# A change to a kernel

A Trainium2 kernel in raw Bass for eight cores. Each change is traced through the code before it is run; then its result is given, and at the end why.

## The inputs

From the reference program:

~~~python
D_MODEL = 2048
BATCH = 32
SEQ = 256
DEPTH = 2
DEC_BATCH = 2
DEC_SEQ = 1024
GRID_W = 64
D_MIX = D_MODEL
D_A = D_MIX // 2
D_B = D_MIX // 4
D_C = D_MIX - D_A - D_B
LRU_BLOCKS = 8
LRU_BW = D_A // LRU_BLOCKS
LRU_C = 8.0
CONV_A_W = 4
FNET_GROUPS = 4
FNET_GW = D_B // FNET_GROUPS
CONV_C_W = 31
D_IN = 2 * D_A + D_B + 2 * D_C
D_FF = ((8 * D_MODEL + 3 * 256 - 1) // (3 * 256)) * 256
N_MOD = 6
EPS = 1e-6
def setup_inputs(seed: int = 0) -> dict:
    key = jax.random.key(seed)
    ks = jax.random.split(key, 32)
    f32 = jnp.float32
    def nrm(k, shape, scale):
        return jax.random.normal(k, shape, f32) * scale
    a0 = jax.random.uniform(ks[12], (DEPTH, 2, D_A), f32, minval=0.9, maxval=0.999)
    return {
        "x_prompt": nrm(ks[0], (BATCH, SEQ, D_MODEL), 1.0),
        "x_sample": nrm(ks[1], (DEC_BATCH, DEC_SEQ, D_MODEL), 1.0),
        "c": nrm(ks[2], (DEC_BATCH, D_MODEL), 1.0),
        "state_lru": nrm(ks[3], (DEC_BATCH, DEPTH, 2, D_A), 1.0),
        "c_ctx": nrm(ks[4], (D_MODEL,), 1.0),
        "w_mod": nrm(ks[5], (DEPTH, D_MODEL, N_MOD * D_MODEL), 0.5 * D_MODEL ** -0.5),
        "b_mod": nrm(ks[6], (DEPTH, N_MOD * D_MODEL), 0.02),
        "norm_mix": 1.0 + nrm(ks[7], (DEPTH, D_MODEL), 0.02),
        "norm_ffn": 1.0 + nrm(ks[8], (DEPTH, D_MODEL), 0.02),
        "w_in": nrm(ks[9], (DEPTH, D_MODEL, D_IN), D_MODEL ** -0.5),
        "conv_a_w": nrm(ks[10], (DEPTH, CONV_A_W, D_A), CONV_A_W ** -0.5),
        "conv_a_b": nrm(ks[11], (DEPTH, D_A), 0.02),
        "lru_wa": nrm(ks[13], (DEPTH, 2, LRU_BLOCKS, LRU_BW, LRU_BW), LRU_BW ** -0.5),
        "lru_ba": nrm(ks[14], (DEPTH, 2, D_A), 0.02),
        "lru_wx": nrm(ks[15], (DEPTH, 2, LRU_BLOCKS, LRU_BW, LRU_BW), LRU_BW ** -0.5),
        "lru_bx": nrm(ks[16], (DEPTH, 2, D_A), 0.02),
        "lru_lam": jnp.log(a0) - jnp.log1p(-a0),
        "conv_c_w": nrm(ks[17], (DEPTH, CONV_C_W, D_C), CONV_C_W ** -0.5),
        "conv_c_b": nrm(ks[18], (DEPTH, D_C), 0.02),
        "ln_c_g": 1.0 + nrm(ks[19], (DEPTH, D_C), 0.02),
        "ln_c_b": nrm(ks[20], (DEPTH, D_C), 0.02),
        "out_norm": 1.0 + nrm(ks[21], (DEPTH, D_MIX), 0.02),
        "w_out": nrm(ks[22], (DEPTH, D_MIX, D_MODEL), D_MIX ** -0.5),
        "w_gu": nrm(ks[23], (DEPTH, D_MODEL, 2 * D_FF), D_MODEL ** -0.5),
        "w_down": nrm(ks[24], (DEPTH, D_FF, D_MODEL), D_FF ** -0.5),
        "final_norm": 1.0 + nrm(ks[25], (D_MODEL,), 0.02),
    }
~~~

## The kernel

This version passes the check below. Parts that the changes do not touch are left out, as marked.

~~~python
import math
from contextlib import ExitStack
import numpy as np
import concourse.bass as bass
import concourse.mybir as mybir
from concourse.bass_utils import run_bass_kernel_spmd
F32 = mybir.dt.float32
BF16 = mybir.dt.bfloat16
AF = mybir.ActivationFunctionType
ALU = mybir.AluOpType
D = 2048
NT = 1280
SEG = 256
NSEG = 5
L = 2
D_A, D_B, D_C = 1024, 512, 512
D_IN = 3584
D_FF = 5632
NHT = D_FF // 128
EPS = 1e-6
CH = [(0, 512), (512, 512), (1024, 256)]
CHSEG = [(0, 2), (2, 2), (4, 1)]
CJ = [0, 0, 1]
BLK = 4096
XW, MW = 21790, 10240
FTO = [0, 1, 2, 3, 4, 5, 6, 7, 8, 9, 13, 14, 15, 10, 11, 12]
PV_LAYER = [("nm", 16), ("nf", 16), ("caw", 32), ("cab", 8), ("ba", 16), ("bx", 16), ("lam", 16),
            ("ccb", 4), ("lng", 4), ("lnb", 4), ("on", 16), ("bmod", 96)]
PV_OFF = {}
# ... lines 30 to 36 left out
NPV = _o
HEAD = 3
COLS = {"out1": 3072, "inB": 2048, "dgC": 31 * 128}
def mods_after(l, at):
    k = at[0]
    if k == "start":
        return [(0, at[1])]
    if k == "A":
        return [(0, 16 + 2 * at[1] + at[2])] if l == 0 else []
    if k == "C":
        return [(0, 32 + at[1])] if l == 0 else []
    if k == "out1":
        return [(0, 36 + at[1] // 2)] if l == 0 and at[1] % 2 else []
    t = at[1]
    if l:
        return []
    if t < 4:
        return [(0, 40 + 2 * t), (0, 41 + 2 * t)]
    if t < 12:
        return [(1, 2 * (t - 4)), (1, 2 * (t - 4) + 1)]
    return [(1, 16 + t - 12)]
def ffn_nk(q):
    return 8 if q < 5 else 4
def ffn_order(q):
    ts = [q * 8 + tl for tl in range(ffn_nk(q))]
    if q == 0:
        return [(t, c) for c in range(3) for t in ts[:HEAD]] + [(t, c) for t in ts[HEAD:] for c in range(3)]
    return [(t, c) for t in ts for c in range(3)]
FFN_ALL = [tc for q in range(6) for tc in ffn_order(q)]
def plan():
    ev = []
    def use(b, few):
        ev.append((b, True, few))
        ev.append((b, False, few))
    for l in range(L):
        if l == 0:
            for i in range(16):
                for m in mods_after(0, ("start", i)):
                    use(("mod",) + m, False)
        ev.append((("inA", l, 0), True, True))
        for n in range(8):
            ev.append((("inA", l, n), False, True))
            if n < 7:
                ev.append((("inA", l, n + 1), True, True))
            for m in mods_after(l, ("A", n, 0)):
                use(("mod",) + m, True)
            use(("inB", l, n) if n < 4 else ("P", l, n - 4), True)
            for m in mods_after(l, ("A", n, 1)):
                use(("mod",) + m, True)
        for i, b in enumerate([("inC", 0), ("inC", 1), ("dgC", 0), ("inC", 2), ("dgC", 1), ("inC", 3), ("dgC", 2), ("dgC", 3)]):
            use((b[0], l, b[1]), True)
            if i % 2:
                for m in mods_after(l, ("C", i // 2)):
                    use(("mod",) + m, True)
        for q in range(8):
            use(("out1", l, q), True)
            for m in mods_after(l, ("out1", q)):
                use(("mod",) + m, True)
        for flag in (True, False):
            for r in range(2):
                ev.append((("outC", l, r), flag, True))
        for q in range(6):
            for t, c in ffn_order(q):
                if c == 0:
                    ev.append((("gu", l, t), True, False))
                if c == 2:
                    ev.append((("gu", l, t), False, False))
                    for m in mods_after(l, ("F", t)):
                        use(("mod",) + m, False)
            if q < 5:
                for r in range(4):
                    use(("down", l, q, r), False)
        for flag in (True, False):
            for r in range(2):
                ev.append((("down5", l, r), flag, False))
    return ev
def slots(ev):
    ends = {b: i for i, (b, begins, few) in enumerate(ev) if not begins}
    free = [-1] * 5
    out = {}
    for i, (b, begins, few) in enumerate(ev):
        if begins:
            s = min(range(3 if few else 5), key=lambda j: (free[j], j))
            assert free[s] < i
            free[s] = ends[b]
            out[b] = s
    return out
def ffn_of(b):
    if b[0] == "mod":
        return 0 if b[1] or b[2] >= 40 else None
    return b[1] if b[0] in ("gu", "down", "down5") else None
class Sig:
    def __init__(self, sem, counts):
        self.sem, self.counts, self.n, self.known = sem, counts, 0, bool(counts)
    def inc(self, *key, by=1):
        self.n += by
        self.counts[key] = self.n
        return self.sem, by
    def at(self, *key):
        return self.sem, self.counts[key] if self.known else self.counts.get(key, 1)
SIGNALS = [
    "pv", "cv", "h0", "mk", "dsm", "id", "post", *("xin%d" % i for i in range(16)), *("w%d" % i for i in range(5)),
    "lw0", "lw1", "yout", "xst",
    "init", "scv", "mod", "modv", "amod", "lrup", "lrupd", "scth", "xpos",
    "sq", "cs", "rsq", "rec", "dgr", "bc", "rst", "nmt", "hb", "hbv",
    "xa", "xpad", "ph", "conv", "xcb", "gate", "th", "ex", "as2", "sqr", "ya", "gel", "u", "fix", "scan", "st",
    "hsum", "mA",
    "inb", "xbt", "y", "ycp", "p1", "mB",
    "incv", "tg", "glu", "vph", "cc", "vc", "vcb", "vs", "lnm", "lnq", "lnv", "ln", "mC",
# ... lines 146 to 148 left out
class Signals:
    def __init__(self, nc, es, counts):
        self.of = {n: Sig(es.enter_context(nc.semaphore("s_" + n)), counts.setdefault(n, {})) for n in SIGNALS}
    def __getitem__(self, n):
        return self.of[n]
def build_once(counts):
# ... lines 155 to 161 left out
    dr["xT"] = nc.dram_tensor("xT", [128, 16, NT], F32, kind="ExternalInput").ap()
    dr["post"] = nc.dram_tensor("post", [128, 640], F32, kind="ExternalInput").ap()
    dr["cv"] = nc.dram_tensor("cv", [128, 32], F32, kind="ExternalInput").ap()
    dr["h0"] = nc.dram_tensor("h0", [128, L * 2 * 8 * NSEG], F32, kind="ExternalInput").ap()
    dr["mask"] = nc.dram_tensor("mask", [128, 4], F32, kind="ExternalInput").ap()
    dr["pv"] = nc.dram_tensor("pv", [128, NPV], F32, kind="ExternalInput").ap()
    dr["ws"] = nc.dram_tensor("ws", [nmain, 128, BLK], F32, kind="ExternalInput").ap()
    dr["pstr"] = nc.dram_tensor("pstr", [4, 128, BLK], F32, kind="ExternalInput").ap()
    dr["id"] = nc.dram_tensor("id", [128, 128], F32, kind="ExternalInput").ap()
    dr["dsm"] = nc.dram_tensor("dsm", [128, 1280], F32, kind="ExternalInput").ap()
    dr["lruw"] = nc.dram_tensor("lruw", [L * 8, 128, 512], F32, kind="ExternalInput").ap()
    dr["yT"] = nc.dram_tensor("yT", [128, 16, NT], F32, kind="ExternalOutput").ap()
    dr["st"] = nc.dram_tensor("st", [128, L * 2 * 8 * NSEG], F32, kind="ExternalOutput").ap()
    dr["xs"] = nc.dram_tensor("xs", [128, 16, NT], F32).ap()
    with ExitStack() as es:
        def sb(name, shape, dt):
            return es.enter_context(nc.sbuf_tensor("sb_" + name, shape, dt))
# ... lines 179 to 201 left out
        ps = es.enter_context(nc.psum_tensor("ps", [128, 8, 512], F32))
        S = Signals(nc, es, counts)
        block = es.enter_context(nc.Block())
        def f32(reg, off, *shape):
            ap = reg[:, off:off + int(np.prod(shape))]
            return ap.rearrange("p (a b) -> p a b", a=shape[0], b=shape[1]) if len(shape) == 2 else ap
        def b16(reg, off, *shape):
            n = int(np.prod(shape))
            ap = reg[:, off:off + n // 2].bitcast(BF16)[:, 0:n]
            if len(shape) == 2:
                ap = ap.rearrange("p (a b) -> p a b", a=shape[0], b=shape[1])
            if len(shape) == 3:
                ap = ap.rearrange("p (a b c) -> p a b c", a=shape[0], b=shape[1], c=shape[2])
            return ap
# ... lines 216 to 235 left out
        mA, mB, mC = b16(mr, 0, 8, NT), b16(mr, 5120, 4, NT), b16(mr, 7680, 4, NT)
        MG = {"A": mA, "B": mB, "C": mC}
        GROUPS = {"A": (8, 0), "B": (4, 8), "C": (4, 12)}
# ... lines 239 to 242 left out
        def pvc(name, l, col):
            return pv[:, PV_OFF[(name, l)] + col:PV_OFF[(name, l)] + col + 1]
        def pvs(name, l, n):
            return pv[:, PV_OFF[(name, l)]:PV_OFF[(name, l)] + n]
        def modc(l, i, kt, j):
            return modv[:, l, i * 16 + kt, j:j + 1]
        def wblk(b, k):
            s, n = slot_of[b], COLS.get(b[0], BLK)
            ap = wr[:, s, 0:n] if s < 3 else b16(mr, 6144 + 2048 * (s - 3), BLK)[:, 0:n]
            return ap.rearrange("p (k n) -> p k n", k=k, n=n // k)
        def landed(b):
            return S["w%d" % slot_of[b]].at(*b)
# ... lines 255 to 279 left out
        def _(sp):
# ... lines 281 to 287 left out
            for l in range(L):
                src = dr["xT"] if l == 0 else dr["xs"]
                sp.wait_ge(*S["mA"].at(l, 7))
                if l:
                    sp.wait_ge(*S["xst"].at(15, 2))
# ... lines 293 to 340 left out
        def _(pe):
            RINGS = {"main": [0, 1, 2], "gate": [3, 4, 5, 6], "four": [0, 1, 2, 3], "b4": [4], "b5": [5], "b6": [6],
                     "seven": [0, 1, 2, 3, 4, 5, 6]}
            def take(ring, key, release):
                i = ring_at.get(ring, 0)
                ring_at[ring] = i + 1
                bk = RINGS[ring][i % len(RINGS[ring])]
                if owner[bk] is not None:
                    pe.wait_ge(*owner[bk])
                owner[bk] = release
                bank_of[key] = bk
                return bk
            def group(bank, W, pairs, col=0):
                out = ps[:, bank, col:col + W]
                for i, (lt, rh) in enumerate(pairs):
                    ins = pe.matmul(out, lt, rh, start=(i == 0), stop=(i == len(pairs) - 1))
                return ins
            def dense(bank, W, t0, bv, col, rhs, nk):
                return group(bank, W, [(bv[:, kt, col:col + 128], rhs[:, kt, t0:t0 + W]) for kt in range(nk)])
            def mods(l, *at):
                for ml, b in mods_after(l, at):
                    bv = wblk(("mod", ml, b), 16)
                    pe.wait_ge(*landed(("mod", ml, b)))
                    if (ml, b) == (0, 16):
                        pe.wait_ge(*S["modv"].at(0, 0, 1))
                    if (ml, b) == (0, 32):
                        pe.wait_ge(*S["modv"].at(0, 2, 1))
                    if (ml, b) == (0, 40):
                        pe.wait_ge(*S["modv"].at(0, 1, 1))
                    if (ml, b) == (1, 0):
                        pe.wait_ge(*S["modv"].at(0, 3, 1))
                    for tl in range(2):
                        ft = 2 * b + tl
                        group(7, 2, [(bv[:, kt, tl * 128:(tl + 1) * 128], scv[:, kt * 2:kt * 2 + 2])
                                     for kt in range(16)], col=2 * ft).then_inc(*S["mod"].inc(ml, ft))
            def tok_sums(bk, col, src, first, last):
                nb = src.shape[1] // 128
                for i in range(nb):
                    ins = pe.matmul(ps[:, bk, col + 2 * i:col + 2 * i + 2], src[:, i * 128:(i + 1) * 128], ones[:, 0:2],
                                    start=first and i == 0, stop=last and i == nb - 1)
                return ins
            def norm_sums(tag, c, i):
                W = CH[c][1]
                if i == 0:
                    last = ("nm", "nf").index(tag[0]) if tag[0] != "fn" else None
                    take(("b4", "b5", "b6")[c], (tag, c),
                         S["fin"].at(15, c) if last is None else S["nmt"].at(tag[1], last, c, 15))
                pe.wait_ge(*S["sq"].at(tag, i, c))
                tok_sums(bank_of[(tag, c)], 0, sqb[:, (3 * i + c if tag == ("nm", 0) else i) % 2, 0:W], i == 0, i == 15).then_inc(*S["cs"].inc(tag, i, c))
            def spread(tag, c, bk):
                W = CH[c][1]
                pe.wait_ge(*S["dgr"].at(tag, c))
                pe.matmul(ps[:, bk, 0:W], onesf[:], dg[:, 0:W], start=True, stop=True).then_inc(*S["bc"].inc(tag, c))
            def norm_spread(tag, c):
                spread(tag, c, bank_of[(tag, c)])
            def group_spread(tag, c):
                spread(tag, c, take("b6", ("bc", tag, c), S["rst"].at(tag, c)))
            def group_sums(l, g, i):
                tag, nt = (g, l), GROUPS[g][0]
                if i == 0:
                    take("b4" if g == "B" else "b5", tag, S["rsq"].at(tag))
                pe.wait_ge(*S["sq"].at(tag, i))
                tok_sums(bank_of[tag], 0, sq2[:, i % 2, :], i == 0, i == nt - 1).then_inc(*S["cs"].inc(tag, i))
            def ln_sums(l, j, c):
                t0, W = CH[c]
                if j == 0 and c == 0:
                    take("b4", ("ln", l), S["lnv"].at(l))
                bk = bank_of[("ln", l)]
                pe.wait_ge(*S["vcb"].at(l, j, c))
                tok_sums(bk, t0 // 64, sqb[:, 0, 0:W], j == 0 and c == 0, False)
                pe.wait_ge(*S["sq"].at(("L", l), j, c))
                tok_sums(bk, 20 + t0 // 64, sqb[:, 1, 0:W], False, j == 3 and c == 2).then_inc(*S["vs"].inc(l, j, c))
            def c_sums(l, j, c):
                t0, W = CH[c]
                tag = ("C", l)
                if j == 0 and c == 0:
                    take("b5", tag, S["rsq"].at(tag))
                pe.wait_ge(*S["sq"].at(tag, j, c))
                tok_sums(bank_of[tag], t0 // 64, sqb[:, (3 * j + c) % 2, 0:W], j == 0 and c == 0,
                         j == 3 and c == 2).then_inc(*S["cs"].inc(tag, j, c))
            def xa(l, n, c):
                b = ("inA", l, n)
                t0, W = CH[c]
                if c == 0:
                    pe.wait_ge(*landed(b))
                if n == 0:
                    pe.wait_ge(*S["hb"].at(l, 0, c, 15))
                    if l == 0:
                        pe.wait_ge(*S["hbv"].at(c, 9))
                bk = take("main", ("xa", l, n, c), S["xpad"].at(l, n, c))
                dense(bk, W, t0, wblk(b, 16), 0, hb, 16).then_inc(*S["xa"].inc(l, n, c))
            def gates(l, n, p):
                lw = lruwb[:, n % 2, :].rearrange("p (g j) -> p g j", g=4, j=128)
                d, c = p // 3, p % 3
                t0, W = CH[c]
                if p == 0:
                    pe.wait_ge(*S["lw%d" % (n % 2)].at(l, n))
                    pe.wait_ge(*S["xcb"].at(l, n))
                for g in range(2):
                    bk = take("gate", ("gate", l, n, p, g), S["th"].at(l, n, p, g))
                    group(bk, W, [(lw[:, 2 * g + d, :], xcb[:, t0:t0 + W])]).then_inc(*S["gate"].inc(l, n, p, g))
            def ya(l, n, c):
                t0, W = CH[c]
                bk = take("main" if n else "gate", ("ya", l, n, c), S["gel"].at(l, n, c))
                dense(bk, W, t0, wblk(("inA", l, n), 16), 128, hb, 16).then_inc(*S["ya"].inc(l, n, c))
            def y_dft(l, tile, parts):
                for s in parts:
                    for st in (2 * s, 2 * s + 1):
                        if st in (0, 4, 8):
                            pe.wait_ge(*S["xbt"].at(l, tile, st // 4))
                        if st % 2 == 0:
                            bk = take("gate", ("y", l, tile, s), S["ycp"].at(l, tile, s))
                        ins = group(bk, 256, [(xbT[:, tile % 2, st * 128:(st + 1) * 128], ccsc)], col=256 * (st % 2))
                    ins.then_inc(*S["y"].inc(l, tile, s))
            def in_b(l, tile, c):
                t0, W = CH[c]
                b = ("inB", l, tile)
                if c == 0:
                    pe.wait_ge(*landed(b))
                bk = take("main", ("inb", l, tile, c), S["xbt"].at(l, tile, c))
                dense(bk, W, t0, wblk(b, 16), 0, hb, 16).then_inc(*S["inb"].inc(l, tile, c))
            def p_dft(l, h, tile):
                Y = Ys[tile]
# ... lines 464 to 475 left out
                group(bk, 256, pairs).then_inc(*S["p1"].inc(l, h, tile))
            def fill(l, n):
                for k in range(4):
                    if k == 0 and 1 <= n <= 4:
                        y_dft(l, n - 1, range(4))
                    if n < 4 and k < 3:
                        in_b(l, n, k)
                    if n >= 4:
                        p_dft(l, n - 4, k)
                    if k == 0 and 1 <= n <= 4:
                        y_dft(l, n - 1, [4])
                if n == 7:
                    for k in range(4):
                        p_dft(l, 4, k)
            def stage_ab(l):
                for c in range(3):
                    xa(l, 0, c)
                    ya(l, 0, c)
                for n in range(8):
                    for c in range(3):
                        gates(l, n, 2 * c)
                        gates(l, n, 2 * c + 1)
                        if n:
                            ya(l, n, c)
                        else:
                            xa(l, 1, c)
                    for c in range(3):
                        if 0 < n < 7:
                            xa(l, n + 1, c)
                    mods(l, "A", n, 0)
                    fill(l, n)
                    mods(l, "A", n, 1)
            def in_c(l, j):
                b = ("inC", l, j)
                bv = wblk(b, 16)
                pe.wait_ge(*landed(b))
                for c, (t0, W) in enumerate(CH):
                    for h in range(2):
                        release = S["tg"].at(l, j, c) if h else S["glu"].at(l, j, c)
                        bk = take("four", ("incv", l, j, c, h), release)
                        dense(bk, W, t0, bv, 128 * h, hb, 16).then_inc(*S["incv"].inc(l, j, c, h))
                        k = 2 * c + h
                        if j == 2 and 1 <= k <= 4:
                            group_sums(l, "B", k - 1)
                        if j == 3 and k != 4:
                            group_sums(l, "A", k + 3 - (k == 5))
            def conv_c(l, j):
# ... lines 523 to 539 left out
            def stage_c(l):
                in_c(l, 0)
                in_c(l, 1)
                mods(l, "C", 0)
                conv_c(l, 0)
                in_c(l, 2)
# ... lines 546 to 578 left out
            def tail_pass(l, kind, rhs, tag):
# ... lines 580 to 582 left out
                for c, (t0, W) in enumerate(CH):
                    for ft in range(16):
# ... lines 585 to 590 left out
                        if c or ft >= 3:
                            k = 16 * c + ft - 3
                            norm_sums(tag, k // 16, k % 16)
                        if c and ft == 9:
                            norm_spread(tag, c - 1)
                for i in range(13, 16):
                    norm_sums(tag, 2, i)
                norm_spread(tag, 2)
            def ffn(l):
                for q in range(6):
                    nk = ffn_nk(q)
                    for t, c in ffn_order(q):
                        t0, W = CH[c]
                        b = ("gu", l, t)
                        bv = wblk(b, 16)
                        if c == 0:
                            pe.wait_ge(*landed(b))
                        if t == 0:
                            pe.wait_ge(*S["hb"].at(l, 1, c, 15))
                        for h in range(2):
                            release = S["actb"].at(l, t, c) if h else S["sil"].at(l, t, c)
                            bk = take("seven", ("gu", l, t, c, h), release)
                            dense(bk, W, t0, bv, 128 * h, hb, 16).then_inc(*S["gu"].inc(l, t, c, h))
                        if c == 2:
                            mods(l, "F", t)
                    if q == 5:
                        return
                    for i in range(48):
                        r, fl, c = i // 12, i // 3 % 4, i % 3
                        t0, W = CH[c]
                        b = ("down", l, q, r)
                        if i % 12 == 0:
                            pe.wait_ge(*landed(b))
                        if i < 3:
                            pe.wait_ge(*S["actb"].at(l, q * 8 + nk - 1, c))
                        bk = take("seven", ("dn", l, q, i), S["xup"].at(l, ("F", q), i))
                        dense(bk, W, t0, wblk(b, 8), 128 * fl, actb, nk).then_inc(*S["dn"].inc(l, q, i))
            pe.wait_ge(*S["init"].at())
            pe.wait_ge(*S["scv"].at(2))
            for i in range(16):
                for c in range(3):
                    norm_sums(("nm", 0), c, i)
                if i % 2:
                    mods(0, "start", i // 2)
            for c in range(3):
                norm_spread(("nm", 0), c)
            for i in range(8, 16):
                mods(0, "start", i)
            for l in range(L):
                stage_ab(l)
# ... lines 641 to 646 left out
        def _(act):
            def square(tag, i, c, k, src):
                W = CH[c][1]
                act.activation(out=sqb[:, k % 2, 0:W], in_=src, func=AF.Square, scale=1.0).then_inc(*S["sq"].inc(tag, i, c))
            def norm_square(tag, c, i):
                t0, W = CH[c]
                if c or i >= 2:
                    pk = 16 * c + i - 2
                    act.wait_ge(*S["cs"].at(tag, pk % 16, pk // 16))
                square(tag, i, c, i, x[:, i, t0:t0 + W])
            def root(tag, c, n):
                if c is None:
                    nb, key = 10, tag
                    act.wait_ge(*(S["cs"].at(tag, n - 1, 2) if tag[0] == "C" else S["cs"].at(tag, n - 1)))
                else:
                    nb, key = CH[c][1] // 128, (tag, c)
                    act.wait_ge(*S["cs"].at(tag, n - 1, c))
                act.activation(out=rt[:, c or 0, 0:nb], in_=ps[:, bank_of[key], 0:2 * nb:2], func=AF.Sqrt,
                               scale=1.0 / (n * 128),
                               bias=cst[:, 0:1]).then_inc(*(S["rsq"].inc(tag) if c is None else S["rsq"].inc(tag, c)))
            def spread_out(tag, c, to):
                t0, W = CH[c]
                act.wait_ge(*S["bc"].at(tag, c))
                act.activation(out=to[:, t0:t0 + W], in_=ps[:, bank_of[("bc", tag, c)], 0:W], func=AF.Copy,
                               scale=1.0).then_inc(*S["rst"].inc(tag, c))
            def shift(l, which, c):
                si = 0 if which == 0 else 3
                t0, W = CH[c]
                act.wait_ge(*S["modv"].at(l, which, 1))
                for kt in range(16):
                    act.wait_ge(*S["nmt"].at(l, which, c, kt))
                    act.activation(out=hb[:, kt, t0:t0 + W], in_=tmps[kt % 4][:, 0:W], func=AF.Identity, scale=1.0,
                                   bias=modc(l, si, kt, CJ[c])).then_inc(*S["hb"].inc(l, which, c, kt))
            def lru_params(l):
                act.activation(out=lrup[:, l, 2, :], in_=pvs("lam", l, 16), func=AF.Exp,
                               scale=-1.0).then_inc(*S["lrup"].inc(l, 0))
                act.wait_ge(*S["lrup"].at(l, 0))
                act.activation(out=lrup[:, l, 2, :], in_=lrup[:, l, 2, :], func=AF.Ln, scale=1.0,
                               bias=cst[:, 1:2]).then_inc(*S["lrup"].inc(l, 1))
            def xpad_in(l, n, c):
                t0, W = CH[c]
                g0, ng = CHSEG[c]
                act.wait_ge(*S["xa"].at(l, n, c))
                act.activation(out=xpads[n % 2][:, g0:g0 + ng, 2:258],
                               in_=ps[:, bank_of[("xa", l, n, c)], 0:W].rearrange("p (a b) -> p a b", a=ng, b=SEG),
                               func=AF.Copy, scale=1.0).then_inc(*S["xpad"].inc(l, n, c))
            def xcb_in(l, n):
                act.wait_ge(*S["conv"].at(l, n, 3))
                act.activation(out=xcb, in_=xcs[n % 2], func=AF.Copy, scale=1.0).then_inc(*S["xcb"].inc(l, n))
            def tanhs(l, n, p):
                d, c = p // 3, p % 3
                t0, W = CH[c]
                for g, to in enumerate((aset[n % 2][d], uset[n % 2][d])):
                    act.wait_ge(*S["gate"].at(l, n, p, g))
                    act.activation(out=to[:, t0:t0 + W], in_=ps[:, bank_of[("gate", l, n, p, g)], 0:W], func=AF.Tanh,
                                   scale=0.5, bias=lrup[:, l, g, d * 8 + n:d * 8 + n + 1]).then_inc(
                                       *S["th"].inc(l, n, p, g))
            def gelu(l, n, c):
                t0, W = CH[c]
                act.wait_ge(*S["ya"].at(l, n, c))
                act.activation(out=Gs[n % 2][:, t0:t0 + W], in_=ps[:, bank_of[("ya", l, n, c)], 0:W],
                               func=AF.Gelu_apprx_tanh, scale=1.0).then_inc(*S["gel"].inc(l, n, c))
            def exp_a(l, n, d):
                a = aset[n % 2][d]
                act.wait_ge(*S["th"].at(l, n, 3 * d + 2, 1))
                act.activation(out=a, in_=a, func=AF.Exp, scale=lrup[:, l, 2, d * 8 + n:d * 8 + n + 1],
                               bias=lrup[:, l, 2, d * 8 + n:d * 8 + n + 1]).then_inc(*S["ex"].inc(l, n, d))
            def square_a(l, n, d):
                act.wait_ge(*S["ex"].at(l, n, d))
                if l or n:
                    pn = 8 * l + n - 1
                    act.wait_ge(*S["u"].at(pn // 8, pn % 8, d, 0))
                act.activation(out=sr[d], in_=aset[n % 2][d], func=AF.Square, scale=1.0).then_inc(*S["as2"].inc(l, n, d))
            def root_a(l, n, d):
                act.wait_ge(*S["as2"].at(l, n, d))
                act.activation(out=sr[d], in_=sr[d], func=AF.Sqrt, scale=-1.0,
                               bias=cst[:, 1:2]).then_inc(*S["sqr"].inc(l, n, d))
            def stage_ab(l):
                act.wait_ge(*S["lrupd"].at(l, 4))
                act.wait_ge(*S["hb"].at(l, 0, 2, 15))
                if l:
                    act.wait_ge(*S["xst"].at(15, 2))
                for c in range(3):
                    xpad_in(l, 0, c)
                for c in range(3):
                    gelu(l, 0, c)
                xcb_in(l, 0)
                for n in range(8):
                    for p in range(4):
                        tanhs(l, n, p)
                    if n:
                        gelu(l, n, 0)
                    tanhs(l, n, 4)
                    tanhs(l, n, 5)
                    if n:
                        gelu(l, n, 1)
                        gelu(l, n, 2)
                    exp_a(l, n, 0)
                    exp_a(l, n, 1)
                    square_a(l, n, 0)
                    square_a(l, n, 1)
                    if n < 7:
                        if n:
                            act.wait_ge(*S["mA"].at(l, n - 1))
                        for c in range(3):
                            xpad_in(l, n + 1, c)
                    root_a(l, n, 0)
                    root_a(l, n, 1)
                    if 1 <= n <= 4:
                        for s in range(5):
                            act.wait_ge(*S["y"].at(l, n - 1, s))
                            act.activation(out=Ys[n - 1][:, 2 * s:2 * s + 2, :],
                                           in_=ps[:, bank_of[("y", l, n - 1, s)], 0:512].rearrange(
# ... lines 760 to 763 left out
            def glu_gate(l, j, c):
                t0, W = CH[c]
                act.wait_ge(*S["incv"].at(l, j, c, 1))
                if j:
                    act.wait_ge(*S["glu"].at(l, j - 1, c))
                act.activation(out=T1[:, t0:t0 + W], in_=ps[:, bank_of[("incv", l, j, c, 1)], 0:W], func=AF.Tanh,
                               scale=0.5).then_inc(*S["tg"].inc(l, j, c))
            def conv_out(l, j, c):
                t0, W = CH[c]
                act.wait_ge(*S["cc"].at(l, j, c))
                act.activation(out=vcs[j][:, t0:t0 + W], in_=ps[:, bank_of[("cc", l, j, c)], 0:W], func=AF.Identity,
                               scale=0.5, bias=pvc("ccb", l, j)).then_inc(*S["vc"].inc(l, j, c))
            def group_square(l, g, i):
                tag = (g, l)
                if i >= 2:
                    act.wait_ge(*S["cs"].at(tag, i - 2))
                elif g == "A":
                    act.wait_ge(*S["cs"].at(("B", l), i + 2))
                if g == "A":
                    act.wait_ge(*S["mA"].at(l, i))
                act.activation(out=sq2[:, i % 2, :], in_=MG[g][:, i, :], func=AF.Square,
                               scale=1.0).then_inc(*S["sq"].inc(tag, i))
            def stage_c(l):
                for c in range(3):
                    glu_gate(l, 0, c)
                for c in range(3):
                    glu_gate(l, 1, c)
                act.wait_ge(*S["mA"].at(l, 7))
                for c in range(3):
                    conv_out(l, 0, c)
# ... lines 794 to 828 left out
            def ln_parts(l, j, c):
                t0, W = CH[c]
                act.wait_ge(*S["vc"].at(l, j, c))
                if j or c:
                    act.wait_ge(*S["vs"].at(l, (3 * j + c - 1) // 3, (3 * j + c - 1) % 3))
                act.activation(out=sqb[:, 0, 0:W], in_=vcs[j][:, t0:t0 + W], func=AF.Copy,
                               scale=1.0).then_inc(*S["vcb"].inc(l, j, c))
                square(("L", l), j, c, 1, vcs[j][:, t0:t0 + W])
            def stage_out(l):
# ... lines 838 to 859 left out
                for c in range(3):
                    spread_out(("C", l), c, rstd)
            def tail_pass(l, kind, tag, to):
                for c in range(3):
                    for i in range(16):
                        act.wait_ge(*S["xup"].at(l, kind, c, i))
                        norm_square(tag, c, i)
                    root(tag, c, 16)
                for c in range(3):
                    if to is not None:
                        shift(*to, c)
            def ffn(l):
                act.wait_ge(*S["hb"].at(l, 1, 2, 15))
                for k, (t, c) in enumerate(FFN_ALL):
                    t0, W = CH[c]
                    act.wait_ge(*S["gu"].at(l, t, c, 0))
                    if k >= 2:
                        act.wait_ge(*S["actb"].at(l, *FFN_ALL[k - 2]))
                    act.activation(out=th[:, k % 2, 0:W], in_=ps[:, bank_of[("gu", l, t, c, 0)], 0:W],
                                   func=AF.Silu, scale=1.0).then_inc(*S["sil"].inc(l, t, c))
# ... lines 880 to 911 left out
        def _(dve):
            spreads = None
            def recip(tag, c):
                nb = 10 if c is None else CH[c][1] // 128
                r = rt[:, 3 if tag[0] == "lrs" else (c or 0), 0:nb]
                key = (tag,) if c is None else (tag, c)
                dve.wait_ge(*S["rsq"].at(*key))
                dve.reciprocal(out=r, in_=r).then_inc(*S["rec"].inc(*key))
                dve.wait_ge(*S["rec"].at(*key))
            def diagonal(tag, c, r):
                nonlocal spreads
                nb = CH[c][1] // 128
                if spreads is not None:
                    dve.wait_ge(*spreads)
                spreads = S["bc"].at(tag, c)
                dve.tensor_tensor(out=dg[:, 0:128 * nb].rearrange("p (a b) -> p a b", a=nb, b=128),
                                  in0=ident[:].unsqueeze(1).to_broadcast([128, nb, 128]),
                                  in1=r.unsqueeze(2).to_broadcast([128, nb, 128]),
                                  op=ALU.mult).then_inc(*S["dgr"].inc(tag, c))
            def norm_prep(tag, c):
                recip(tag, c)
                diagonal(tag, c, rt[:, c, 0:CH[c][1] // 128])
            def group_prep(tag, c, row=0):
                diagonal(tag, c, rt[:, row, CH[c][0] // 128:(CH[c][0] + CH[c][1]) // 128])
            def mod_final(l, part):
                pm = ps[:, 7, 0:192].rearrange("p (f j) -> p f j", f=96, j=2)
                f0, f1 = {0: (0, 32), 2: (32, 48), 1: (48, 80), 3: (80, 96)}[part]
                dve.wait_ge(*S["mod"].at(l, {0: 31, 2: 63, 1: 79, 3: 95}[part] if l == 0 else 95))
                for j in range(2):
                    dve.tensor_tensor(out=modv[:, l, f0:f1, j], in0=pm[:, f0:f1, j],
                                      in1=pv[:, PV_OFF[("bmod", l)] + f0:PV_OFF[("bmod", l)] + f1],
                                      op=ALU.add).then_inc(*S["modv"].inc(l, part, j))
                if part >= 2:
                    return
                gname, si = (("nm", 1), ("nf", 4))[part]
                dve.wait_ge(*S["modv"].at(l, part, 1))
                for j in range(2):
                    dve.scalar_tensor_tensor(out=Amod[:, l, part, :, j], in0=modv[:, l, si * 16:(si + 1) * 16, j],
                                             scalar=1.0, in1=pvs(gname, l, 16), op0=ALU.add,
                                             op1=ALU.mult).then_inc(*S["amod"].inc(l, part, j))
            def lru_params(l):
                dve.tensor_scalar(out=lrup[:, l, 0, :], in0=pvs("ba", l, 16), scalar1=0.5, scalar2=None,
                                  op0=ALU.mult).then_inc(*S["lrupd"].inc(l, 2))
                dve.tensor_scalar(out=lrup[:, l, 1, :], in0=pvs("bx", l, 16), scalar1=0.5, scalar2=None,
                                  op0=ALU.mult).then_inc(*S["lrupd"].inc(l, 3))
                dve.wait_ge(*S["lrup"].at(l, 1))
                dve.tensor_scalar(out=lrup[:, l, 2, :], in0=lrup[:, l, 2, :], scalar1=-4.0, scalar2=None,
                                  op0=ALU.mult).then_inc(*S["lrupd"].inc(l, 4))
            def add_pos(kt, at):
                xv = x[:, kt, 0:1024].rearrange("p (a b) -> p a b", a=16, b=64)
                if kt < 8:
                    tb = post[:, kt * 16:kt * 16 + 16].unsqueeze(2).to_broadcast([128, 16, 64])
                else:
                    tb = post[:, 128 + (kt - 8) * 64:192 + (kt - 8) * 64].unsqueeze(1).to_broadcast([128, 16, 64])
                dve.wait_ge(*S["xin%d" % kt].at(at))
                dve.tensor_tensor(out=xv, in0=xv, in1=tb, op=ALU.add).then_inc(*S["xpos"].inc(at, kt))
            def norm(l, which, c):
                tag = (("nm", "nf")[which], l)
                t0, W = CH[c]
                dve.wait_ge(*S["amod"].at(l, which, 1))
                dve.wait_ge(*S["bc"].at(tag, c))
                for kt in range(16):
                    k = 16 * c + kt
                    if k >= 4:
                        dve.wait_ge(*S["hb"].at(l, which, (k - 4) // 16, (k - 4) % 16))
                    dve.scalar_tensor_tensor(out=tmps[kt % 4][:, 0:W], in0=x[:, kt, t0:t0 + W],
                                             scalar=Amod[:, l, which, kt, CJ[c]:CJ[c] + 1],
                                             in1=ps[:, bank_of[(tag, c)], 0:W],
                                             op0=ALU.mult, op1=ALU.mult).then_inc(*S["nmt"].inc(l, which, c, kt))
                    if c == 0 and kt == 3:
                        norm_prep(tag, 2)
            def scale_group(l, g, i):
                nt, g0 = GROUPS[g]
                dve.wait_ge(*S["rst"].at((g, l), 2))
                dve.scalar_tensor_tensor(out=MG[g][:, i, :], in0=MG[g][:, i, :], scalar=pvc("on", l, g0 + i),
                                         in1=rstd[:, :], op0=ALU.mult, op1=ALU.mult).then_inc(*S["msc"].inc(l, g, i))
            def update(bank, gate, l, ft, c, key):
                t0, W = CH[c]
                dve.scalar_tensor_tensor(out=x[:, ft, t0:t0 + W], in0=ps[:, bank, 0:W], scalar=modc(l, gate, ft, CJ[c]),
                                         in1=x[:, ft, t0:t0 + W], op0=ALU.mult, op1=ALU.add).then_inc(*S["xup"].inc(l, *key))
# ... lines 992 to 1038 left out
            def out_a(l, n):
                u, v = uset[n % 2]
                dve.wait_ge(*S["st"].at(l, n, 1))
                dve.tensor_tensor(out=u, in0=u, in1=v, op=ALU.add).then_inc(*S["hsum"].inc(l, n))
                dve.wait_ge(*S["hsum"].at(l, n))
                dve.wait_ge(*S["gel"].at(l, n, 2))
                dve.tensor_tensor(out=mA[:, n, :], in0=u, in1=Gs[n % 2], op=ALU.mult).then_inc(*S["mA"].inc(l, n))
            def fill(l, n):
                if n < 4:
                    for c, (t0, W) in enumerate(CH):
                        dve.wait_ge(*S["inb"].at(l, n, c))
                        dve.tensor_copy(out=xbT[:, n % 2, t0:t0 + W],
                                        in_=ps[:, bank_of[("inb", l, n, c)], 0:W]).then_inc(*S["xbt"].inc(l, n, c))
                for h in ([n - 4] if n >= 4 else []) + ([4] if n == 7 else []):
                    for tile in range(4):
                        dve.wait_ge(*S["p1"].at(l, h, tile))
                        dve.tensor_copy(out=mB[:, tile, 256 * h:256 * (h + 1)],
                                        in_=ps[:, bank_of[("p1", l, h, tile)], 0:256]).then_inc(*S["mB"].inc(l, h, tile))
            def stage_ab(l):
                conv(l, 0)
                for n in range(8):
                    if n < 7:
                        conv(l, n + 1)
                    fill(l, n)
                    lru(l, n, 0)
                    lru(l, n, 1)
                    out_a(l, n)
# ... lines 1066 to 1117 left out
            def ln_apply(l, j, h):
                if h == 0:
                    dve.wait_ge(*S["rst"].at(("mean", l), 2))
                    dve.tensor_tensor(out=vcs[j], in0=vcs[j], in1=mean, op=ALU.subtract).then_inc(*S["ln"].inc(l, j, 0))
                else:
                    dve.wait_ge(*S["ln"].at(l, j, 0))
                    dve.wait_ge(*S["rst"].at(("lrs", l), 2))
                    dve.tensor_tensor(out=vcs[j], in0=vcs[j], in1=rstd[:, :], op=ALU.mult).then_inc(*S["ln"].inc(l, j, 1))
# ... lines 1126 to 1151 left out
                    if 42 <= i <= 45:
                        scale_group(l, "C", i - 42)
            def tail_pass(l, kind, gate, tag, to):
                for c in range(3):
                    for ft in range(16):
                        dve.wait_ge(*S["tp"].at(l, kind, c, ft))
                        update(bank_of[("tp", l, kind, c, ft)], gate, l, ft, c, (kind, c, ft))
                        if c and ft == 5:
                            norm_prep(tag, c - 1)
                for c in range(3):
                    after(c, to)
            def after(c, to):
                if to is not None:
                    norm(*to, c)
                    return
                t0, W = CH[c]
                dve.wait_ge(*S["bc"].at(("fn", 0), c))
                for kt in range(16):
                    dve.scalar_tensor_tensor(out=x[:, kt, t0:t0 + W], in0=x[:, kt, t0:t0 + W], scalar=pvc("fn", 0, kt),
                                             in1=ps[:, bank_of[(("fn", 0), c)], 0:W], op0=ALU.mult,
                                             op1=ALU.mult).then_inc(*S["fin"].inc(kt, c))
                    if c == 0 and kt == 3:
                        norm_prep(("fn", 0), 2)
            def ffn(l):
                for q in range(6):
                    for t, c in ffn_order(q):
                        t0, W = CH[c]
                        if l == 0 and t == 4 and c == 0:
                            mod_final(0, 3)
                        dve.wait_ge(*S["sil"].at(l, t, c))
                        dve.wait_ge(*S["gu"].at(l, t, c, 1))
                        if q and t % 8 == 0 and c == 0:
                            dve.wait_ge(*S["dn"].at(l, q - 1, 47))
                        dve.tensor_tensor(out=actb[:, t % 8, t0:t0 + W], in0=th[:, FFN_ALL.index((t, c)) % 2, 0:W],
                                          in1=ps[:, bank_of[("gu", l, t, c, 1)], 0:W],
                                          op=ALU.mult).then_inc(*S["actb"].inc(l, t, c))
                    if q == 5:
                        if l == 0:
                            for part in range(4):
                                mod_final(1, part)
                        return
                    if q == 0:
                        dve.wait_ge(*S["modv"].at(l, 3, 1))
                    for i in range(48):
                        ft, c = i // 3, i % 3
                        dve.wait_ge(*S["dn"].at(l, q, i))
                        update(bank_of[("dn", l, q, i)], 5, l, ft, c, (("F", q), i))
            dve.memset(cst[:, 0:1], EPS)
            dve.memset(cst[:, 1:2], 1.0)
            dve.memset(cst[:, 2:3], 0.0)
            dve.memset(stout[:], 0.0)
            dve.memset(onesf[:], 1.0)
# ... lines 1204 to 1222 left out
            for c, (t0, W) in enumerate(CH):
                dve.wait_ge(*S["bc"].at(("nm", 0), c))
                for kt in range(16):
                    dve.tensor_tensor(out=x[:, kt, t0:t0 + W], in0=x[:, kt, t0:t0 + W],
                                      in1=ps[:, bank_of[(("nm", 0), c)], 0:W],
                                      op=ALU.mult).then_inc(*S["nmt"].inc(0, 0, c, kt))
            mod_final(0, 0)
            dve.wait_ge(*S["amod"].at(0, 0, 1))
            dve.wait_ge(*S["nmt"].at(0, 0, 2, 9))
# ... lines 1232 to 1246 left out
def build_program():
    counts = {}
    build_once(counts)
    return build_once(counts)
def _fm(v, ntile):
    return np.ascontiguousarray(np.asarray(v, np.float32).reshape(ntile, 128).T)
def _pos_embed():
    t = np.arange(1024)
    r = (t // 64).astype(np.float32)
    col = (t % 64).astype(np.float32)
    nf = D // 4
    omega = (1.0 / (np.float32(10000.0) ** (np.arange(nf, dtype=np.float32) / np.float32(nf)))).astype(np.float32)
    def enc(p):
        ang = (p[:, None] * omega[None, :]).astype(np.float32)
        return np.concatenate([np.sin(ang), np.cos(ang)], axis=-1)
    return np.concatenate([enc(r), enc(col)], axis=-1).astype(np.float32)
def _pos_table():
    pe = _pos_embed().reshape(16, 64, 16, 128)
    by_row = pe[:, 0, 0:8, :].transpose(2, 1, 0).reshape(128, 128)
    by_col = pe[0, :, 8:16, :].transpose(2, 1, 0).reshape(128, 512)
    return np.ascontiguousarray(np.concatenate([by_row, by_col], axis=1))
def _kblock(w, kt):
    ncols = w.shape[1]
    return w.reshape(kt, 128, ncols).transpose(1, 0, 2).reshape(128, kt * ncols)
def _dft_mats():
    def cs(n):
        k = np.arange(n, dtype=np.float64)
        ang = 2.0 * np.pi * np.outer(k, k) / n
        return np.cos(ang), np.sin(ang)
# ... lines 1276 to 1287 left out
    def pblocks(pc, pns):
        out = np.zeros((4, 128, BLK), np.float32)
        for q in range(4):
            out[q, :, 0:2048] = _kblock(pc[:, q * 256:(q + 1) * 256], 8)
            out[q, :, 2048:4096] = _kblock(pns[:, q * 256:(q + 1) * 256], 8)
        return out
# ... lines 1294 to 1299 left out
_CACHE = {}
def prepare_inputs(x_prompt, x_sample, c, state_lru, c_ctx, w_mod, b_mod, norm_mix, norm_ffn, w_in,
# ... lines 1302 to 1314 left out
    def put(name, l, arr):
        o = PV_OFF[(name, l)]
        pv[:, o:o + arr.shape[1]] = arr
# ... lines 1318 to 1385 left out
    for core in range(8):
        if core < 2:
            X = np.concatenate([x_sample[core], x_prompt[core]], axis=0)
            cv0 = c[core]
        else:
            X = np.concatenate([x_prompt[2 + 5 * (core - 2) + i] for i in range(5)], axis=0)
# ... lines 1392 to 1407 left out
def kernel(**inputs):
    f32 = np.float32
    in_maps = prepare_inputs(**inputs)
    if "nc" not in _CACHE:
        _CACHE["nc"] = build_program()
    nc = _CACHE["nc"]
    res = run_bass_kernel_spmd(nc, in_maps, core_ids=list(range(8)))
    return assemble(res.results)
def assemble(results):
# ... lines 1417 to 1420 left out
    for core in range(8):
        r = results[core]
        Y = np.asarray(r["yT"], f32).transpose(2, 1, 0).reshape(NT, D)
# ... lines 1424 to 1436 left out
~~~

## The check

Each version is built for the chip and then run in the instruction-level simulator with its race detector on. The run must end, and the outputs must be finite and agree with the reference within bounds. A version can fail by a data race, a semaphore race, a deadlock, NaN or inf, wrong values, a read of memory that it has not written, or a refusal by the build. The simulator fills memory that was never written with NaN and refuses most reads of bytes that still belong to an earlier tile.

## Change 1, to the kernel above

~~~diff
--- before.py
+++ after.py
@@ -47,14 +47,13 @@
         return [(0, 32 + at[1])] if l == 0 else []
     if k == "out1":
         return [(0, 36 + at[1] // 2)] if l == 0 and at[1] % 2 else []
-    t = at[1]
     if l:
         return []
-    if t < 4:
-        return [(0, 40 + 2 * t), (0, 41 + 2 * t)]
-    if t < 12:
-        return [(1, 2 * (t - 4)), (1, 2 * (t - 4) + 1)]
-    return [(1, 16 + t - 12)]
+    if k == "F":
+        t = at[1]
+        return [(0, 40 + t)] if t < 8 else [(1, t - 8)]
+    q, r = at[1:]
+    return [(1, 36 + 3 * q + r - 1)] if 1 <= r and 3 * q + r <= 12 else []
 def ffn_nk(q):
     return 8 if q < 5 else 4
 def ffn_order(q):
@@ -106,6 +105,8 @@
             if q < 5:
                 for r in range(4):
                     use(("down", l, q, r), False)
+                    for m in mods_after(l, ("D", q, r)):
+                        use(("mod",) + m, False)
         for flag in (True, False):
             for r in range(2):
                 ev.append((("down5", l, r), flag, False))
@@ -492,18 +493,23 @@
                     xa(l, 0, c)
                     ya(l, 0, c)
                 for n in range(8):
+                    if n == 0:
+                        for c in range(3):
+                            xa(l, 1, c)
+                        mods(l, "A", n, 0)
                     for c in range(3):
                         gates(l, n, 2 * c)
                         gates(l, n, 2 * c + 1)
                         if n:
                             ya(l, n, c)
                         else:
-                            xa(l, 1, c)
-                    for c in range(3):
-                        if 0 < n < 7:
-                            xa(l, n + 1, c)
-                    mods(l, "A", n, 0)
-                    fill(l, n)
+                            in_b(l, 0, c)
+                    if n:
+                        for c in range(3):
+                            if n < 7:
+                                xa(l, n + 1, c)
+                        mods(l, "A", n, 0)
+                        fill(l, n)
                     mods(l, "A", n, 1)
             def in_c(l, j):
                 b = ("inC", l, j)
@@ -625,6 +631,8 @@
                             pe.wait_ge(*S["actb"].at(l, q * 8 + nk - 1, c))
                         bk = take("seven", ("dn", l, q, i), S["xup"].at(l, ("F", q), i))
                         dense(bk, W, t0, wblk(b, 8), 128 * fl, actb, nk).then_inc(*S["dn"].inc(l, q, i))
+                        if i % 12 == 11:
+                            mods(l, "D", q, r)
             pe.wait_ge(*S["init"].at())
             pe.wait_ge(*S["scv"].at(2))
             for i in range(16):
@@ -731,6 +739,8 @@
                 for c in range(3):
                     gelu(l, 0, c)
                 xcb_in(l, 0)
+                for c in range(3):
+                    xpad_in(l, 1, c)
                 for n in range(8):
                     for p in range(4):
                         tanhs(l, n, p)
@@ -745,9 +755,8 @@
                     exp_a(l, n, 1)
                     square_a(l, n, 0)
                     square_a(l, n, 1)
-                    if n < 7:
-                        if n:
-                            act.wait_ge(*S["mA"].at(l, n - 1))
+                    if 0 < n < 7:
+                        act.wait_ge(*S["mA"].at(l, n - 1))
                         for c in range(3):
                             xpad_in(l, n + 1, c)
                     root_a(l, n, 0)
@@ -1158,26 +1167,26 @@
                         update(bank_of[("tp", l, kind, c, ft)], gate, l, ft, c, (kind, c, ft))
                         if c and ft == 5:
                             norm_prep(tag, c - 1)
-                for c in range(3):
-                    after(c, to)
-            def after(c, to):
-                if to is not None:
-                    norm(*to, c)
-                    return
+                    if c and to is None:
+                        final(c - 1)
+                if to is None:
+                    final(2)
+                else:
+                    for c in range(3):
+                        norm(*to, c)
+            def final(c):
                 t0, W = CH[c]
                 dve.wait_ge(*S["bc"].at(("fn", 0), c))
                 for kt in range(16):
                     dve.scalar_tensor_tensor(out=x[:, kt, t0:t0 + W], in0=x[:, kt, t0:t0 + W], scalar=pvc("fn", 0, kt),
                                              in1=ps[:, bank_of[(("fn", 0), c)], 0:W], op0=ALU.mult,
                                              op1=ALU.mult).then_inc(*S["fin"].inc(kt, c))
-                    if c == 0 and kt == 3:
+                    if c == 1 and kt == 3:
                         norm_prep(("fn", 0), 2)
             def ffn(l):
                 for q in range(6):
                     for t, c in ffn_order(q):
                         t0, W = CH[c]
-                        if l == 0 and t == 4 and c == 0:
-                            mod_final(0, 3)
                         dve.wait_ge(*S["sil"].at(l, t, c))
                         dve.wait_ge(*S["gu"].at(l, t, c, 1))
                         if q and t % 8 == 0 and c == 0:
@@ -1191,6 +1200,8 @@
                                 mod_final(1, part)
                         return
                     if q == 0:
+                        if l == 0:
+                            mod_final(0, 3)
                         dve.wait_ge(*S["modv"].at(l, 3, 1))
                     for i in range(48):
                         ft, c = i // 3, i % 3
~~~

### Trace

1. The hunks in order.
   - `mods_after`: new placement of modulation blocks after FFN tiles ("F") and after down quarters ("D"). It touches the weight slots, PSUM bank 7 and the `mod` counts.
   - `plan`: `use` of the "D" blocks after each `("down", l, q, r)`.
   - PE `stage_ab`: at n=0, `xa(l, 1, c)` and the first mods come before the gates, and `in_b(l, 0, c)` replaces `xa` among them.
   - PE `ffn`: `mods(l, "D", q, r)` at `i % 12 == 11`.
   - ACT `stage_ab`: `xpad_in(l, 1, c)` comes before the n loop.
   - DVE `tail_pass`: `after` is split, and `final(c - 1)` is called inside the loop.
   - DVE `ffn`: `mod_final(0, 3)` moves from t=4 to the end of q=0.

2. Is every block issued exactly once? For layer 0, "start" gives 0..15, A gives 16..31, C gives 32..35, out1 gives 36..39, and F with t=0..7 gives 40..47. For layer 1, F with t=8..43 gives 0..35. D gives `36 + 3*q + r - 1`: q=0 gives 36, 37, 38 and q=3 gives 45, 46, 47. At q=4, r=1 makes 13 > 12, so nothing is issued. That is 48 blocks per layer, with none repeated. `plan` calls the same function at the same points as the PE, so slots follow the PE order. How `consumed` frees a slot is left out.

3. PE `stage_ab`, n=0. Ring "main" holds banks 0, 1, 2. `xa(l,0,c)` takes them with release `xpad(l,0,c)`, and `ya(l,0,c)` takes gate banks (3, 4, 5 at l=0). `xa(l,1,c)` then waits for `xpad(l,0,c)`, which ACT issues first in its stage. `in_b(l,0,c)` waits for `xpad(l,1,c)`.
   - Could ACT hold that back behind work the PE has not issued? The ACT order is xpad 0, gelu 0, `xcb_in`, xpad 1, tanhs. `xcb_in` waits for `conv(l,0,3)`, and the printed DVE `conv(l, 0)` precedes everything else in its stage. `xa(l,1,c)` is already ahead of the gates on the PE, so no cycle appears in the printed lines; the body of `conv` is left out.
   - The first mods wait for `modv(0,0,1)`, which `mod_final(0, 0)` gives before the DVE's stage.
   - `fill(l, 0)` did only the three `in_b(l, 0, k)`, so skipping it at n=0 drops no `y_dft` or `p_dft`. The `xbt` releases come from DVE `fill(l, 0)` after `conv(l, 1)`, whose input ACT now fills earlier.

4. ACT `xpad_in(l, 1, c)` writes `xpads[1]`. At l=0 it is the first chunk write there, and no `mA` wait existed for n=0 before (`if n:`). For n≥1 the wait `mA.at(l, n - 1)` is retained.

5. DVE `final`. After the c=1 loop, `final(0)` waits for `bc(("fn",0),0)`. The PE issues that spread at c=1, ft=9, and it needs `dgr` from `norm_prep(tag, 0)` at c=1, ft=5, already behind the DVE. ACT has read chunk 0 of `x` for its squares before `rsq`, and `rsq` precedes `rec`, `dgr` and `bc`, so overwriting chunk 0 follows those reads. After the c=2 loop come `final(1)`, with `norm_prep(tag, 2)` at kt=3, and `final(2)`. Chunk 2's `rsq` needs only PE sums and ACT squares whose `xup` are all given. `fin` still counts c = 0, 1, 2. No hang.

6. `mod_final(0, 3)` at the end of q=0 waits for `mod.at(0, 95)`. Layer 0's last block, 47, is issued at F t=7, and blocks 40..47 ascend, so that count covers f 80..96. The PE reaches t=7 within q=0.

7. Do the early "D" blocks collide with that read? Block (1,36) writes bank 7, columns 144..147, at i=23 of q=0, while the guard `modv.at(0, 3, 1)` sits on block (1,0) at t=8, later in PE order. The DVE waits for `modv(0,3,1)` before update i=0. Ring "seven" makes the PE wait at i=7 at the latest for an `xup` of update i=0 or an owner older still; by i=23 it has waited for updates up to about 16. `xup` is therefore a chain that puts both `mod_final(0,3)` reads before the first "D" write. Ordered, though by a different wait than the guard.

8. Now the layer-1 reader. `mod_final(1, part)` waits for `S["mod"].at(l, ... if l == 0 else 95)`, that is, the count recorded when ft=95 was issued. Is ft=95 still the last increment? PE order for layer 1:
   - D q=0: blocks 36..38, then F t=8..15: blocks 0..7.
   - D q=1: 39..41, then t=16..23: 8..15.
   - D q=2: 42..44, then t=24..31: 16..23.
   - D q=3: 45, 46, 47, so ft=95 falls here.
   - F t=32..39: blocks 24..31, then t=40..43: blocks 32..35.

   `mod` increments follow PE order, so with layer 0's 96 the value at (1,95) is 96 + 72 = 168. The 24 increments for ft 48..71 come afterwards, ending at 192. The wait covers none of these.

9. Does another wait cover them? The DVE calls `mod_final(1, part)` after the q=5 `actb` loop. Its last PE wait is `gu.at(0, 43, 2, 1)`. The PE issues `mods(l, "F", 42)` before that matmul, and the Trainium skill's TensorE page says matmuls complete in program order, so blocks up to (1,34) are covered. But `if c == 2: mods(l, "F", t)` for t=43 comes after `gu(43,2,1)`. Block (1,35), ft 70 and 71, first waits for its DMA `landed`, then runs 32 matmuls into bank 7, columns 140..143.

10. Part 1 reads `pm[:, 48:80, j]`, columns 96..159 of bank 7, which includes 140..143. Between `gu(43,2,1)` and that read the DVE waits only for `modv`, `amod` and the stale `mod` value, all met without block 35. Parts 0 and 2 read bank 7 as well while the PE may be writing it; the Trainium skill's PSUM page calls any same-bank, same-quadrant access by two engines at once a collision. Could `down5` or a later wait intervene? Those come after `mod_final(1)` on the DVE. In the old placement ft=95 was issued at t=43, last of all, so the same constant was sound.

11. Weighing: the placement changes in steps 3 to 7 close on printed waits. The one fault is the wait on `mod.at(1, 95)`, which no longer names the last increment. The DVE's reads of bank 7 have no order with the PE's writes of ft 70 and 71, on every schedule. Wrong `modv` values for layer 1 could follow, but the unordered pair is met first. The forecast is a data race on PSUM bank 7 between PE `mods(0, "F", 43)` and DVE `mod_final(1, ...)`.

Verdict before the run: it fails with a data race (chance of passing: 4 in 100).

### Result

The version failed with a data race.

~~~text
PsumBankConflict: PSUM bank conflict (core 0): DVE READ(ps) and the earlier PE WRITE(ps) both use PSUM bank 7, partitions 0-31, and nothing orders them: the earlier instruction is PE instruction #12689 and engine DVE is only synchronized with PE instructions through #12657.
Prior Instruction I-14896 :  PE Matmult out=[dt.float32@ps_set+3726:[[4096, 128], [1, 2]]] in=[dt.bfloat16@sb_scv_set+30:[[32, 128], [1, 2]], dt.bfloat16@sb_wr_set+12160:[[12288, 128], [1, 128]]] start_tensor_calc=False stop_tensor_calc=True tile_size=(128, 128) tile_position=(0, 0)  update:S[s_mod]++1
Current Instruction I-31530 : DVE TensorTensor out=[dt.float32@sb_modv_set+192:[[384, 128], [2, 32]]] in=[dt.float32@ps_set+3584:[[4096, 128], [2, 32]], dt.float32@sb_pv_set+392:[[504, 128], [1, 32]]] op=AluOpType.add  update:S[s_modv]++1
~~~

## Why change 1 failed

Another version passed the same check. Against the failing version:

~~~diff
--- before.py
+++ after.py
@@ -368,7 +368,7 @@
                         pe.wait_ge(*S["modv"].at(0, 2, 1))
                     if (ml, b) == (0, 40):
                         pe.wait_ge(*S["modv"].at(0, 1, 1))
-                    if (ml, b) == (1, 0):
+                    if (ml, b) == (1, 36):
                         pe.wait_ge(*S["modv"].at(0, 3, 1))
                     for tl in range(2):
                         ft = 2 * b + tl
@@ -945,7 +945,7 @@
             def mod_final(l, part):
                 pm = ps[:, 7, 0:192].rearrange("p (f j) -> p f j", f=96, j=2)
                 f0, f1 = {0: (0, 32), 2: (32, 48), 1: (48, 80), 3: (80, 96)}[part]
-                dve.wait_ge(*S["mod"].at(l, {0: 31, 2: 63, 1: 79, 3: 95}[part] if l == 0 else 95))
+                dve.wait_ge(*S["mod"].at(l, {0: 31, 2: 63, 1: 79, 3: 95}[part] if l == 0 else 71))
                 for j in range(2):
                     dve.tensor_tensor(out=modv[:, l, f0:f1, j], in0=pm[:, f0:f1, j],
                                       in1=pv[:, PV_OFF[("bmod", l)] + f0:PV_OFF[("bmod", l)] + f1],
~~~

The new `mods_after` issues layer 1's blocks 36 to 47 under "D" and blocks 0 to 35 under `[(1, t - 8)]`. So ft 95 (block 47) is issued after the last down quarter of q=3, and the last block is 35, at t=43. `mod_final(1, part)` still waits for `mod` at (1, 95): 96 + 72 = 168 of 192. The DVE's latest PE wait is then `gu` at (0, 43, 2, 1), and `mods(l, "F", t)` for t=43 follows that matmul.

The message fits. `ps_set+3726` is bank 7 (start 3584), column 142, so ft 71. PE #12689 minus #12657 is 32, the two 16-matmul groups of ft 70 and 71. `modv_set+192` with 32 elements is layer 1, part 0, j=0. That read takes the even columns 0 to 62, so the bytes differ and the bank is shared.

The message gives the rule applied. The Trainium skill's PSUM page says a TensorE write and a VectorE read of one bank and quadrant at once collide, even at disjoint columns. In the kernel before the change, t=43 issued block 47, so 95 named the last increment. The repair's `else 71` waits for 192, which covers every block: a cure. Its other line moves a guard on the PE to block (1, 36); that guard cannot hold the DVE's read behind block 35.

A chip could be harmed (not run): overlap raises an error and corrupts reads, and part 1 could read columns 140 to 143 before they are written.

The trace in hindsight. One detail is false: step 10 lists `amod` among the DVE's waits, but `mod_final` only increments it; the conclusion does not depend on it. Steps 8 and 9 decided it: the value 168, the 24 later increments and the position of `mods(l, "F", 43)` all recount correctly. Step 10 led with part 1 and its overlapping columns, then added that parts 0 and 2 share the bank. The message names part 0, which runs first and touches other columns. The later pass removes the doubts on hang or values left in steps 3 to 5 for the simulator's run. Step 2 leaned on the unseen `consumed`, steps 3 and 4 on `conv`, and step 5 partly on left-out lines of `tail_pass`.

To carry over. When a change reorders the work that increments a counted semaphore, find every wait that names one key as the last increment and recompute which key is now issued last. For PSUM, test the whole bank and quadrant, not just the columns read.
